# A change to a kernel

A Trainium2 kernel in Tile for eight cores. Each change is traced through the code before it is run; then its result is given, and at the end why.

## The inputs

From the reference program:

~~~python
D_MODEL = 1024
BATCH = 1
SEQ = 1024
DEPTH = 1
D_CONV = D_MODEL // 2
CONV_GROUPS = 8
CONV_WIDTH = 3
N_HEADS = 8
HEAD_DIM = 64
N_KV = 2
HPG = N_HEADS // N_KV
D_ATTN = N_HEADS * HEAD_DIM
D_MIX = D_CONV + D_ATTN
KV_DIM = N_KV * HEAD_DIM
CMP_LEN = 32
CMP_STRIDE = 16
CMP_HIDDEN = 2 * HEAD_DIM
SEL_LEN = 64
TOP_N = 16
WINDOW = 512
Q_BLOCK = 128
D_FF = -(-8 * D_MODEL // (3 * 256)) * 256
D_IN = 3 * D_CONV + D_ATTN + 6 * KV_DIM + 3 * N_HEADS
NEG = -1e30
FORCE = 1e9
kernel_name = "hybrid_conv_nsa_sandwich_adaln"
_drawn_inputs = setup_float32
def setup_float32(seed: int = 0) -> dict:
    key = jax.random.key(0)
    ks = jax.random.split(key, 24)
    f32 = jnp.float32
    L = DEPTH
    def nrm(k, shape, s):
        return jax.random.normal(k, shape, f32) * s
    def gain(k, shape):
        return 1.0 + 0.02 * jax.random.normal(k, shape, f32)
    return {
        "x": nrm(ks[0], (BATCH, SEQ, D_MODEL), 1.0),
        "c": nrm(ks[1], (BATCH, D_MODEL), 1.0),
        "w_mod": nrm(ks[2], (L, D_MODEL, 6 * D_MODEL), 0.5 * D_MODEL ** -0.5),
        "b_mod": nrm(ks[3], (L, 6 * D_MODEL), 0.01),
        "g_pre_mix": gain(ks[4], (L, D_MODEL)),
        "w_in": nrm(ks[5], (L, D_MODEL, D_IN), D_MODEL ** -0.5),
        "conv_w": nrm(ks[6], (L, CONV_WIDTH, D_CONV), CONV_WIDTH ** -0.5),
        "pos_cmp": nrm(ks[7], (L, CMP_LEN, HEAD_DIM), 0.1),
        "w_ck1": nrm(ks[8], (L, CMP_LEN, HEAD_DIM, CMP_HIDDEN), (CMP_LEN * HEAD_DIM) ** -0.5),
        "w_ck2": nrm(ks[9], (L, CMP_HIDDEN, HEAD_DIM), CMP_HIDDEN ** -0.5),
        "w_cv1": nrm(ks[10], (L, CMP_LEN, HEAD_DIM, CMP_HIDDEN), (CMP_LEN * HEAD_DIM) ** -0.5),
        "w_cv2": nrm(ks[11], (L, CMP_HIDDEN, HEAD_DIM), CMP_HIDDEN ** -0.5),
        "g_conv_out": gain(ks[12], (L, D_CONV)),
        "g_attn_out": gain(ks[13], (L, D_ATTN)),
        "w_out": nrm(ks[14], (L, D_MIX, D_MODEL), D_MIX ** -0.5),
        "g_post_mix": gain(ks[15], (L, D_MODEL)),
        "g_pre_ffn": gain(ks[16], (L, D_MODEL)),
        "w_gate": nrm(ks[17], (L, D_MODEL, D_FF), D_MODEL ** -0.5),
        "w_up": nrm(ks[18], (L, D_MODEL, D_FF), D_MODEL ** -0.5),
        "w_down": nrm(ks[19], (L, D_FF, D_MODEL), D_FF ** -0.5),
        "g_post_ffn": gain(ks[20], (L, D_MODEL)),
    }
def setup_float32(seed=0):
    import zlib
    import numpy as np
    out = dict(_drawn_inputs(seed))
    spreads = {}
    factors = {'b_mod': 3.569,
     'g_pre_mix': 6.708,
     'pos_cmp': 3.848,
     'g_conv_out': 28.447,
     'g_attn_out': 28.659,
     'g_post_mix': 8.0,
     'g_pre_ffn': 22.236,
     'g_post_ffn': 35.063}
    for name, (base, spread) in spreads.items():
        noise = np.random.default_rng([zlib.crc32(name.encode()), seed]).standard_normal(out[name].shape)
        drawn = base * np.exp(spread * noise) if base else spread * noise
        out[name] = __import__('jax').numpy.asarray(drawn.astype(out[name].dtype))
    for name, factor in factors.items():
        out[name] = (out[name] * factor).astype(out[name].dtype)
    return out
def setup_inputs():
    return {k: jnp.asarray(v).astype(jnp.bfloat16) for k, v in setup_float32(0).items()}
~~~

## The kernel

This version passes the check below. Parts that the changes do not touch are left out, as marked.

~~~python
from contextlib import ExitStack
import numpy as np
from concourse import mybir
import concourse.bass as bass
from concourse.libnrt import PhysicalAddress, logical_to_physical_core_id, get_dma_mask_from_physical
RG = [list(range(8))]
ALL = ("core_a", "core_b", "hbm")
NEGV = -1e30
F32 = mybir.dt.float32
BF = mybir.dt.bfloat16
FP = mybir.dt.float16
AF = mybir.ActivationFunctionType
OP = mybir.AluOpType
AX = mybir.AxisListType
# ... lines 15 to 25 left out
def _tables():
# ... lines 27 to 32 left out
    for h in range(8):
        sl = 2.0 ** -(h + 1)
# ... lines 35 to 50 left out
def _targets(arm):
    me = int(arm) % 128
    r = arm.logical % 8
    base = arm.logical - r
    def to(d):
        ph = logical_to_physical_core_id(base + d, 0)
        mask = 0xFFFF if d == r else get_dma_mask_from_physical(me, ph)
        return PhysicalAddress.from_phys(ph).pnc, mask
    def back(d):
        ph = logical_to_physical_core_id(base + d, 0)
        return 0xFFFF if d == r else get_dma_mask_from_physical(ph, me)
    return r, to, back
def kernel(tc, ins, outs):
    nc = tc.nc
    PE, ACT, DVE, POOL, SP = nc.tensor, nc.scalar, nc.vector, nc.gpsimd, nc.sync
    out = outs[0]
    aug_d = nc.inline_tensor(_tables())
    def after(i, *deps):
        for d in deps:
            tc.add_manual_dep(i.ins, d.ins.name,
                              mybir.DependencyInfo(mybir.DependencyClass.Sync, mybir.DependencyReason.DATA),
                              reason="pacing of the weight loads")
    with ExitStack() as st:
        wp = st.enter_context(tc.sbuf_pool(name="wp", bufs=1))
        ap = st.enter_context(tc.sbuf_pool(name="ap", bufs=1))
        wk = st.enter_context(tc.sbuf_pool(name="wk", bufs=2))
        pp = st.enter_context(tc.psum_pool(name="pp", bufs=3))
        po = st.enter_context(tc.psum_pool(name="po", bufs=1))
        st.enter_context(tc.manual_schedule())
        def ps(name, shape=(128, 512), dt=F32):
            return pp.tile(list(shape), dt, name=name, tag="ps")
        def ps2(name, tag):
            return po.tile([128, 8, 128], F32, name=name, tag=tag)
        def T(shape, dt, name, tag=None):
            return ap.tile(list(shape), dt, name=name, tag=tag or name)
        ACT.preload_act_table_set(LNEXP)
        cT = T([128, 1], BF, "cT")
        SP.dma_start(out=cT[:], in_=ins["c"][0, :].rearrange("(p o) -> p o", o=1))
        wm1 = wp.tile([128, 2048], BF, name="wm1", tag="wm1")
        SP.dma_start(out=wm1[:], in_=ins["w_mod"][0, :, 0:2048])
        xin = T([128, 1024], BF, "xin")
        SP.dma_start(out=xin[:], in_=ins["x"][0, :, :])
        vecr = T([100, 128], BF, "vecr")
        def vload(eng, nm, r0, n):
            eng.dma_start(out=vecr[r0:r0 + n, :], in_=ins[nm][0, :].rearrange("(r p) -> r p", p=128))
        vload(SP, "b_mod", 0, 48)
        vload(SP, "g_pre_mix", 48, 8)
        win_v = ins["w_in"][0].rearrange("(k p) n -> p k n", p=128)
        def wload(name, lo, hi, tag, gate=None):
            t = wp.tile([128, 8, hi - lo], BF, name=name, tag=tag)
            i = SP.dma_start(out=t[:], in_=win_v[:, :, lo:hi])
# ... lines 102 to 130 stand in the diff
            ACT.activation(dst, dst, AF.Exp, scale=-1.0)
            DVE.tensor_scalar(dst, dst, 1.0, None, OP.add)
            DVE.reciprocal(dst, dst)
        def rstd_of(ss, n, scale, name):
            r = wk.tile([128, n], F32, name="r_" + name)
            ACT.activation(r[:], ss, AF.Ln, scale=scale, bias=epsc[:])
            ACT.activation(r[:], r[:], AF.Exp, scale=-0.5)
            return r
        th = T([128, 1], F32, "th")
        sigmoid(th[:], cT[:])
        sT = T([128, 2], BF, "sT")
        DVE.tensor_tensor(th[:], th[:], cT[:], OP.mult)
        DVE.tensor_copy(sT[:, 0:1], th[:])
# ... lines 144 to 153 stand in the diff
            with tc.collective(replica_groups=RG, shared_outs=[sg[:]], sems=1) as cc:
                (s,) = cc.sems
                inc = cc.remote_dma_broadcast_einops(sg[:], sm[:], remote_sem=s, repeat="R p f -> S p R f")
                cc.wait_inc(s, inc, acquire=[sg[:]])
            return sg
        def mod_sum(sg, n, name):
# ... lines 160 to 190 stand in the diff
        A1 = T([128, 8], F32, "A1")
# ... lines 192 to 201 stand in the diff
        t4 = T([128, 8, 128], FP, "t4", "t4")
# ... lines 203 to 212 stand in the diff
        aff(cmq[:], zer8[:, :, 0:64], [[128, 8], [-16, 64]], -31, 1, OP.is_ge, NEGV)
        cmT = T([128, 8, 128], BF, "cmT", "cmT")
        aff(cmT[:], zer8[:], [[128, 8], [1, 128]], -31, -16, OP.is_ge, NEGV)
        POOL.memset(cmT[:, 0, 0:31], 0.0)
# ... lines 217 to 223 stand in the diff
        POOL.memset(vcs[:, 64:65], 1.0)
        hal = T([128, 9, 8], BF, "hal")
        POOL.memset(hal[:, 0, :], 0.0)
# ... lines 227 to 265 stand in the diff
        with tc.collective(replica_groups=RG, shared_outs=[recv[0:64], kcv[:], V[:]], sems=3) as cc:
            s1, s2, s3 = cc.sems
            i1 = cc.remote_dma_broadcast_einops(recv[0:64].rearrange("p a b c -> p a (b c)"),
                                                t1[:].rearrange("p a b c -> p a (b c)"), remote_sem=s1, rearrange=A2A)
            i2 = cc.remote_dma_broadcast_einops(kcv[:], t4[:], remote_sem=s2, rearrange=A2A)
            i3 = cc.remote_dma_broadcast_einops(V[:], t2[:], remote_sem=s3, rearrange=A2A)
# ... lines 272 to 281 stand in the diff
            dst = ps2(f"s1{b}", "s1a" if b == 1 else "s1b")
            if j not in nms:
                nms[j] = wk.tile([128, 3], FP, name="nm", bufs=5)
            first = None
            for c0 in range(0, n, 4):
                c1 = min(c0 + 4, n)
                mks = [(i, m_diag if lo + i == j else m_far) for i in range(c0, c1)
                       if lo + i == j or (b == 2 and lo + i == j - 4)]
                mm = PE.matmul(dst[:, c0:c1, :], qj, recv[:, lo + c0:lo + c1, b, :], start=True, stop=not mks)
# ... lines 291 to 356 stand in the diff
            ssy = wk.tile([128, 6], F32, name="ssy")
            eng.tensor_tensor(sq[:, 0:n, :], Yf[:, lo:hi, :], Yf[:, lo:hi, :], OP.mult)
            DVE.tensor_reduce(ssy[:, 0:n], sq[:, 0:n, :], AX.X, OP.add)
            r = rstd_of(ssy[:, 0:n], n, 1.0 / 64, f"a{n}")
            eng.tensor_tensor(ysend[:, lo:hi, :], Yf[:, lo:hi, :], r[:, :, None].broadcast_to([128, n, 64]), OP.mult)
        first_qk = p1_qk(7, 1)
        p1_qk(7, 2)
        cb = T([128, 2], F32, "cb")
        for b in (0, 1):
            pb = ps("pb")
            for l in range(32):
                PE.matmul(pb[:, 0:1], w1[64 * b:64 * b + 64, l, :], posT[64 * b:64 * b + 64, l:l + 1],
# ... lines 369 to 394 left out
        after(SP.dma_start(out=wm2[:], in_=ins["w_mod"][0, :, 2048:6144]), first_qk)
# ... lines 396 to 405 left out
        bs = T([128, 4, 128], BF, "bs")
        yc = T([128, 4, 128], F32, "yc")
        ysq = T([128, 4, 128], BF, "ysq")
        yT = T([128, 8, 128], BF, "yT")
        mh = T([128, 40], F32, "mh")
        def fill_mod():
# ... lines 412 to 415 left out
        def fill_c():
# ... lines 417 to 420 left out
        def fill_v():
            pvv = ps("pvv", (128, 4, 128))
            for i in range(4):
                proj(w_v, i * 128, pvv[:, i, :])
            DVE.tensor_tensor(z[:, :, 2:130], cs[:], pvv[:], OP.mult)
            DVE.tensor_copy(mh[:, 32:40].rearrange("p (a b) -> p a b", a=4), z[:, :, 128:130])
        def fill_b():
            pbb = ps("pbb", (128, 4, 128))
            for i in range(4):
                proj(w_b, i * 128, pbb[:, i, :])
            ACT.copy(bs[:], pbb[:])
# ... lines 432 to 493 stand in the diff
                for i in range(4):
                    dg = wk.tile([128, 128], BF, name="dg", bufs=4)
                    DVE.tensor_scalar(dg[:], ident, gc[:, hf * 4 + i:hf * 4 + i + 1], None, OP.mult)
                    PE.matmul(pg[:, i * 128:(i + 1) * 128], ones[:], dg[:], start=True, stop=True)
                ACT.copy(g[:, hf * 512:(hf + 1) * 512], pg[:])
            return g
        pym = ps2("pym", "s1a")
        pymv = [pym[:, 0:4, :].rearrange("p a b -> p (a b)"), pym[:, 4:8, :].rearrange("p a b -> p (a b)")]
# ... lines 502 to 516 stand in the diff
        FG = [(0, 4), (4, 4), (8, 3)]
        gv = ins["w_gate"][0].rearrange("(k p) n -> p k n", p=128)
        uv = ins["w_up"][0].rearrange("(k p) n -> p k n", p=128)
        dv = ins["w_down"][0].rearrange("(t p) d -> p t d", p=128)
        w_g, w_u, w_d = [], [], []
        def load_gu(i, gate=None):
            f0, n = FG[i]
            tg = wp.tile([128, 8, n * 128], BF, name=f"wg{i}", tag=f"wg{i}")
            tu = wp.tile([128, 8, n * 128], BF, name=f"wu{i}", tag=f"wu{i}")
            d = SP.dma_start(out=tg[:], in_=gv[:, :, f0 * 128:(f0 + n) * 128])
            if gate is not None:
                after(d, gate)
            SP.dma_start(out=tu[:], in_=uv[:, :, f0 * 128:(f0 + n) * 128])
# ... lines 530 to 539 stand in the diff
                DVE.tensor_tensor(t[:, sl], pys[hf], g[:, sl], OP.mult)
            s1_ = wk.tile([128, 1], F32, name="ss1")
            DVE.tensor_tensor(s1_[:], ss[:, 0:1], ss[:, 1:2], OP.add)
            r = rstd_of(s1_[:], 1, 1.0 / 1024, "p")
# ... lines 544 to 571 stand in the diff
            pu = ps("fu", (128, 2, 2, 128))
            n = len(ts)
            for w, p in ((w_g, pg), (w_u, pu)):
                for x, t in enumerate(ts):
                    wt, i = w[t // 4], t % 4
                    if t < 2:
# ... lines 578 to 598 stand in the diff
                    td = wp.tile([128, n, 1024], BF, name=f"wd{f0}", tag=tag)
                    SP.dma_start(out=td[:], in_=dv[:, f0:f0 + n, :])
                    for i in range(n):
# ... lines 602 to 650 stand in the diff
~~~

## The check

Each version is built for the chip and then run in the instruction-level simulator with its race detector on. The run must end, and the outputs must be finite and agree with the reference within bounds. A version can fail by a data race, a semaphore race, a deadlock, NaN or inf, wrong values, a read of memory that it has not written, or a refusal by the build. The simulator fills memory that was never written with NaN and refuses most reads of bytes that still belong to an earlier tile. Tile gives a tile its slot at its first write; tiles of one tag take their slots in the order in which the code first writes them, while other ready work may be reordered; a deadlock over slots is found when the kernel is built. The race detector takes semaphore waits and drains, with what follows from them, as order. Queue order serves between TensorE's matmuls and transposes, except in the row-tile case below; on another engine it does not order a compute instruction's write after an earlier compute instruction's read, whatever the distance. It also counts as data races, when nothing orders them, two engines on one PSUM bank and 32-partition quadrant, reads included; two matmuls from different row tiles of one tiling mode into one bank and quadrant; and two Pool instructions in which different Q7 cores both read or both write the same 16 partitions, the cores being counted from each operand's start partition. A wait on an engine's compute instruction covers its earlier compute instructions. Most reads of SBUF or PSUM bytes last written under another tensor's name are refused, padding included.

## Change 1, to the kernel above

~~~diff
--- before.py
+++ after.py
@@ -102,29 +102,21 @@
             if gate is not None:
                 after(i, gate)
             return t
-        w_q = wload("w_q", 1536, 2048, "wA")
-        vload(SP, "g_pre_ffn", 56, 8)
-        vload(SP, "g_post_mix", 64, 8)
-        vload(SP, "g_post_ffn", 72, 8)
-        vload(SP, "g_conv_out", 80, 4)
-        SP.dma_start(out=vecr[84:96, :], in_=ins["conv_w"][0].rearrange("w (r p) -> (w r) p", p=128))
-        vload(SP, "g_attn_out", 96, 4)
         posr = T([32, 2, 64], BF, "posr")
-        SP.dma_start(out=posr[:], in_=ins["pos_cmp"][0][:, None, :].broadcast_to([32, 2, 64]))
         ones = T([128, 128], BF, "ones")
         DVE.memset(ones[:], 1.0)
         epsc = T([128, 1], F32, "epsc")
         DVE.memset(epsc[:], EPS)
         onef = T([128, 1], F32, "onef")
         DVE.memset(onef[:], 1.0)
-        zer = T([128, 128], BF, "zer")
+        zer = T([128, 512], BF, "zer")
         DVE.memset(zer[:], 0.0)
         identb = T([128, 128], BF, "identb")
         ident = identb[:]
         identf = T([128, 128], FP, "identf")
         def aff(dst, src, pattern, base, cm, op, fill):
             POOL.affine_select(dst, src, pattern, op, fill, base=base, channel_multiplier=cm)
-        aff(ident, zer[:], [[-1, 128]], 0, 1, OP.not_equal, 1.0)
+        aff(ident, zer[:, 0:128], [[-1, 128]], 0, 1, OP.not_equal, 1.0)
         DVE.tensor_copy(identf[:], ident)
         def sigmoid(dst, src, scale=1.0):
             DVE.tensor_scalar(dst, src, scale, -80.0, OP.mult, OP.max)
@@ -144,10 +136,11 @@
         DVE.tensor_tensor(sT[:, 1:2], th[:], sT[:, 0:1], OP.subtract)
         def mod_mm(w, n, name):
             p = ps("p" + name)
-            for i in range(n):
-                PE.matmul(p[:, 2 * i:2 * i + 2], w[:, i * 128:(i + 1) * 128], sT[:], start=True, stop=True)
+            for x in range(n):
+                mm = PE.matmul(p[:, 2 * x:2 * x + 2], w[:, x * 128:(x + 1) * 128], sT[:], start=True, stop=True)
+                i = i if x else mm
             sm = T([128, n], F32, "sm" + name)
-            i = DVE.tensor_reduce(sm[:], p[:, 0:2 * n].rearrange("p (n t) -> p n t", t=2), AX.X, OP.add)
+            DVE.tensor_reduce(sm[:], p[:, 0:2 * n].rearrange("p (n t) -> p n t", t=2), AX.X, OP.add)
             return sm, i
         def mod_gather(sm, n, name):
             sg = T([128, 8, n], F32, "sg" + name)
@@ -160,31 +153,55 @@
             mo = T([128, n], F32, "mo" + name)
             DVE.tensor_reduce(mo[:], sg[:].rearrange("p r f -> p f r"), AX.X, OP.add)
             return mo
-        sm1, sm1i = mod_mm(wm1, 16, "m1")
+        def warm(n):
+            p = ps("warm")
+            for i in range(n):
+                PE.matmul(p[:], zer[:, 0:128], zer[:], start=True, stop=True)
+        sm1, mm1i = mod_mm(wm1, 16, "m1")
+        w_q = wload("w_q", 1536, 2048, "wA", gate=mm1i)
         sg1 = mod_gather(sm1, 16, "m1")
-        w_kv = wload("w_kv", 2048, 2840, "wE", gate=sm1i)
+        w_kv = wload("w_kv", 2048, 2840, "wE")
         pid = SP.partition_id()
-        recv = T([71, 8, 3, 128], FP, "recv")
+        recv = T([128, 8, 3, 128], FP, "recv")
+        DVE.memset(recv[64:128], 0.0)
         SP.dma_start(out=recv[64:71].rearrange("p a b c -> p (a b c)"),
                      in_=aug_d[bass.ds(pid, 1), :, 0:3072].rearrange("a p f -> (a p) f"))
-        kc = T([71, 128], FP, "kc")
+        kc = T([128, 128], FP, "kc")
+        DVE.memset(kc[:], 0.0)
         SP.dma_start(out=kc[64:71, :], in_=aug_d[bass.ds(pid, 1), :, 3072:3200].rearrange("a p f -> (a p) f"))
+        w1 = wp.tile([128, 32, 128], BF, name="w1", tag="w1")
+        SP.dma_start(out=w1[0:64], in_=ins["w_ck1"][0].rearrange("l d h -> d l h"))
+        SP.dma_start(out=w1[64:128], in_=ins["w_cv1"][0].rearrange("l d h -> d l h"))
+        vecr2 = T([44, 128], BF, "vecr2")
+        def vload2(nm, r0, n):
+            SP.dma_start(out=vecr2[r0:r0 + n, :], in_=ins[nm][0, :].rearrange("(r p) -> r p", p=128))
+        SP.dma_start(out=posr[:], in_=ins["pos_cmp"][0][:, None, :].broadcast_to([32, 2, 64]))
+        vload2("g_pre_ffn", 0, 8)
+        vload2("g_post_mix", 8, 8)
+        vload2("g_post_ffn", 16, 8)
+        vload2("g_conv_out", 24, 4)
+        SP.dma_start(out=vecr2[28:40, :], in_=ins["conv_w"][0].rearrange("w (r p) -> (w r) p", p=128))
+        vload2("g_attn_out", 40, 4)
+        w2 = T([128, 2, 64], BF, "w2")
+        SP.dma_start(out=w2[:, 0, :], in_=ins["w_ck2"][0])
+        SP.dma_start(out=w2[:, 1, :], in_=ins["w_cv2"][0])
         junk = T([128, 1024], BF, "junk")
         ss0 = T([128, 1], F32, "ss0")
         ACT.activation(junk[:], xin[:], AF.Square, accum_out=ss0[:])
         rx = rstd_of(ss0[:], 1, 1.0 / 1024, "x")
         xn = T([128, 1024], FP, "xn")
         DVE.tensor_scalar(xn[:], xin[:], rx[:], None, OP.mult)
-        ptx = ps("ptx", (128, 8, 128), FP)
-        for i in range(8):
-            PE.transpose(ptx[:, i, :], xn[:, i * 128:(i + 1) * 128], identf[:])
+        def transpose8(src):
+            pts = [ps("ptx", (128, 8, 128), FP), ps("ptx", (128, 8, 128), FP)]
+            for i in range(8):
+                PE.transpose(pts[i // 4][:, i % 4, :], src[:, i * 128:(i + 1) * 128], identf[:])
+            return pts
+        ptx = transpose8(xn)
+        warm(8)
         pv = ps("pv", (128, 1024), BF)
-        PE.transpose(pv[:, 0:100], vecr[:], ident[0:100, 0:100])
-        PE.transpose(pv[:, 128:160], posr[:].rearrange("p a b -> p (a b)"), ident[0:32, 0:32])
-        vec = T([128, 100], F32, "vec")
-        DVE.tensor_copy(vec[:], pv[:, 0:100])
-        posT = T([128, 32], BF, "posT")
-        DVE.tensor_copy(posT[:], pv[:, 128:160])
+        PE.transpose(pv[:, 0:56], vecr[0:56, :], ident[0:56, 0:56])
+        vec = T([128, 56], F32, "vec")
+        DVE.tensor_copy(vec[:], pv[:, 0:56])
         mo1 = mod_sum(sg1, 16, "m1")
         mc1 = T([128, 16], F32, "mc1")
         DVE.tensor_tensor(mc1[:], mo1[:], vec[:, 0:16], OP.add)
@@ -192,10 +209,10 @@
         DVE.scalar_tensor_tensor(A1[:], mc1[:, 8:16], 1.0, vec[:, 48:56], OP.add, OP.mult)
         def evac_T(dst, pt, A, B):
             for i in range(8):
-                if i % 2 == 0:
-                    DVE.tensor_scalar(dst[:, i, :], pt[:, i, :], A[:, i:i + 1], B[:, i:i + 1], OP.mult, OP.add)
+                if i < 4:
+                    DVE.tensor_scalar(dst[:, i, :], pt[0][:, i, :], A[:, i:i + 1], B[:, i:i + 1], OP.mult, OP.add)
                 else:
-                    ACT.activation(dst[:, i, :], pt[:, i, :], AF.Identity, scale=A[:, i:i + 1], bias=B[:, i:i + 1])
+                    ACT.activation(dst[:, i, :], pt[1][:, i - 4, :], AF.Identity, scale=A[:, i:i + 1], bias=B[:, i:i + 1])
         hT = T([128, 8, 128], FP, "hT")
         evac_T(hT, ptx, A1, mc1[:, 0:8])
         t1 = T([64, 8, 3, 128], FP, "t1", "t1")
@@ -203,10 +220,10 @@
         t2 = T([128, 8, 133], BF, "t2")
         masks = T([128, 4, 128], BF, "masks")
         m_diag, m_far, mT_diag, mT_far = [masks[:, i, :] for i in range(4)]
-        aff(m_diag, zer[:], [[-1, 128]], 0, 1, OP.is_ge, NEGV)
-        aff(m_far, zer[:], [[1, 128]], 0, -1, OP.is_gt, NEGV)
-        aff(mT_diag, zer[:], [[1, 128]], 0, -1, OP.is_ge, NEGV)
-        aff(mT_far, zer[:], [[-1, 128]], 0, 1, OP.is_gt, NEGV)
+        aff(m_diag, zer[:, 0:128], [[-1, 128]], 0, 1, OP.is_ge, NEGV)
+        aff(m_far, zer[:, 0:128], [[1, 128]], 0, -1, OP.is_gt, NEGV)
+        aff(mT_diag, zer[:, 0:128], [[1, 128]], 0, -1, OP.is_ge, NEGV)
+        aff(mT_far, zer[:, 0:128], [[-1, 128]], 0, 1, OP.is_gt, NEGV)
         cmq = T([128, 8, 64], BF, "cmq", "cmq")
         zer8 = T([128, 8, 128], BF, "zer8", "x2")
         POOL.memset(zer8[:], 0.0)
@@ -217,7 +234,6 @@
         anyv = T([128, 1], F32, "anyv")
         aff(anyv[:], onef[:], [[1, 1]], -31, 1, OP.is_ge, 0.0)
         aff(cmq[:, 0, :], cmq[:, 0, :], [[0, 64]], -31, 1, OP.is_ge, 0.0)
-        POOL.memset(kc[0:64, :], 0.0)
         POOL.memset(t2[:, :, 64:65], 1.0)
         POOL.memset(t2[:, :, 129:130], 1.0)
         vcs = T([64, 65], BF, "vcs")
@@ -227,39 +243,44 @@
         def proj(w, c0, dst):
             for k in range(8):
                 PE.matmul(dst, w[:, k, c0:c0 + 128], hT[:, k, :], start=(k == 0), stop=(k == 7))
-        pq = ps("pq", (128, 4, 128))
+        pq = ps2("pq", "s1a")
         for i in range(4):
-            proj(w_q, i * 128, pq[:, i, :])
-            ACT.mul(t1[:, 2 * i, 0, :], pq[0:64, i, :], 0.125)
-            DVE.tensor_scalar(t1[:, 2 * i + 1, 0, :], pq[64:128, i, :], 0.125, None, OP.mult)
+            proj(w_q, i * 128, pq[:, 2 * i - i % 2, :])
+            if i % 2:
+                for half in (0, 1):
+                    src, dst = pq[64 * half:64 * half + 64, 4 * (i // 2):4 * (i // 2) + 2, :], t1[:, 2 * i - 2 + half:2 * i + 2:2, 0, :]
+                    if i == 1:
+                        ACT.mul(dst, src, 0.125)
+                    else:
+                        DVE.tensor_scalar(dst, src, 0.125, None, OP.mult)
         def rep(src):
             return src[:, None, :].broadcast_to([64, 4, 128])
-        pk = ps("pk", (128, 4, 128))
-        for b, c0 in ((0, 256), (1, 512)):
-            proj(w_kv, c0, pk[:, b, :])
-            DVE.tensor_copy(t1[:, 0:4, b + 1, :], rep(pk[0:64, b, :]))
-            ACT.copy(t1[:, 4:8, b + 1, :], rep(pk[64:128, b, :]))
-        pk2 = ps("pk2", (128, 4, 128))
-        for b, c0 in ((0, 0), (1, 128)):
-            proj(w_kv, c0, pk2[:, b, :])
-            DVE.tensor_copy(t4[64 * b:64 * b + 64, 0:4, :], rep(pk2[0:64, b, :]))
-            ACT.copy(t4[64 * b:64 * b + 64, 4:8, :], rep(pk2[64:128, b, :]))
-        pvs = ps("pvs", (128, 2, 152))
+        warm(6)
+        pk = ps2("pk", "s1b")
+        for b, c0, eng in ((0, 256, DVE.tensor_copy), (1, 512, ACT.copy)):
+            p = pk[:, 4 * b, :]
+            proj(w_kv, c0, p)
+            eng(t1[:, 0:4, b + 1, :], rep(p[0:64]))
+            eng(t1[:, 4:8, b + 1, :], rep(p[64:128]))
+        for b, c0, eng in ((0, 0, DVE.tensor_copy), (1, 128, ACT.copy)):
+            p = ps("pk2")[:, 0:128]
+            proj(w_kv, c0, p)
+            eng(t4[64 * b:64 * b + 64, 0:4, :], rep(p[0:64]))
+            eng(t4[64 * b:64 * b + 64, 4:8, :], rep(p[64:128]))
+        pvs = [ps("pvs"), ps("pvw")]
         for b, c0, n in ((1, 640, 152), (0, 384, 128)):
             for k in range(8):
-                PE.matmul(pvs[:, b, 0:n], hT[:, k, :], w_kv[:, k, c0:c0 + n], start=(k == 0), stop=(k == 7))
+                PE.matmul(pvs[b][:, 0:n], hT[:, k, :], w_kv[:, k, c0:c0 + n], start=(k == 0), stop=(k == 7))
         gth = T([128, 24], F32, "gth")
-        sigmoid(gth[:], pvs[:, 1, 128:152])
+        sigmoid(gth[:], pvs[1][:, 128:152])
+        warm(4)
+        pv2 = ps("pv2", (128, 1024), BF)
+        PE.transpose(pv2[:, 0:32], posr[:].rearrange("p a b -> p (a b)"), ident[0:32, 0:32])
+        PE.transpose(pv2[:, 32:76], vecr2[:], ident[0:44, 0:44])
         for b, eng in ((1, ACT.copy), (0, DVE.tensor_copy)):
             eng(t2[:, :, 65 * b:65 * b + 64].rearrange("p (g n) f -> p g n f", g=2),
-                pvs[:, b, 0:128].rearrange("p (g f) -> p g f", g=2)[:, :, None, :].broadcast_to([128, 2, 4, 64]))
-        t2i = DVE.tensor_copy(t2[:, :, 130:133], gth[:].rearrange("p (h c) -> p h c", c=3))
-        w1 = wp.tile([128, 32, 128], BF, name="w1", tag="w1")
-        after(SP.dma_start(out=w1[0:64], in_=ins["w_ck1"][0].rearrange("l d h -> d l h")), t2i)
-        SP.dma_start(out=w1[64:128], in_=ins["w_cv1"][0].rearrange("l d h -> d l h"))
-        w2 = T([128, 2, 64], BF, "w2")
-        SP.dma_start(out=w2[:, 0, :], in_=ins["w_ck2"][0])
-        SP.dma_start(out=w2[:, 1, :], in_=ins["w_cv2"][0])
+                pvs[b][:, 0:128].rearrange("p (g f) -> p g f", g=2)[:, :, None, :].broadcast_to([128, 2, 4, 64]))
+        DVE.tensor_copy(t2[:, :, 130:133], gth[:].rearrange("p (h c) -> p h c", c=3))
         kcv = T([128, 8, 128], FP, "kcv", "kcv")
         V = T([128, 8, 133], BF, "V")
         A2A = "R p S f -> S p R f"
@@ -272,10 +293,17 @@
             cc.wait_inc(s1, i1, acquire=[recv[0:64]])
             cc.wait_inc(s2, i2, acquire=[kcv[:]])
             cc.wait_inc(s3, i3, acquire=[V[:]])
-        nms = {}
+        posT = T([128, 32], BF, "posT")
+        DVE.tensor_copy(posT[:], pv2[:, 0:32])
+        vc2 = T([128, 44], F32, "vc2")
+        DVE.tensor_copy(vc2[:], pv2[:, 32:76])
+        cdiag = T([128, 12, 128], BF, "cdiag")
+        for i in range(12):
+            POOL.tensor_scalar(cdiag[:, i, :], ident, vc2[:, 28 + i:29 + i], None, OP.mult)
+        nms, S1 = {}, {}
         def lo_of(b, j):
             return 0 if b == 1 else max(0, j - 4)
-        def p1_qk(j, b):
+        def p1_qk(j, b, with_c=False):
             qj = recv[:, j, 0, :]
             lo = lo_of(b, j)
             n = j + 1 - lo
@@ -291,66 +319,71 @@
                 first = first or mm
                 for x, (i, mk) in enumerate(mks):
                     PE.matmul(dst[:, i, :], ident, mk, start=False, stop=(x == len(mks) - 1))
+            if b == 2:
+                S1[j] = dst
+            red_c = p1_c(j) if with_c else None
             DVE.tensor_reduce(nms[j][:, b:b + 1], dst[:, 0:n, :].rearrange("p a b -> p (a b)"), AX.X, OP.max, negate=True)
+            if red_c:
+                red_c()
             return first
-        def p1_c(j):
+        def p1_c(j, own_bank=False):
             qj = recv[:, j, 0, :]
-            pc_ = ps("s1c")
+            pc_ = ps("s1c")[:, 0:128] if own_bank else S1[j][:, 5, :]
             PE.matmul(pc_[:, 0:63], qj, kc[:, 0:63], start=True, stop=False)
             PE.matmul(pc_[:, 0:63], ident, cmq[:, j, 0:63], start=False, stop=True)
-            DVE.tensor_reduce(nms[j][:, 0:1], pc_[:, 0:63], AX.X, OP.max, negate=True)
+            return lambda: DVE.tensor_reduce(nms[j][:, 0:1], pc_[:, 0:63], AX.X, OP.max, negate=True)
         def put_m(j):
             pn = ps("pn", (128, 1024), FP)
             PE.transpose(pn[0:3, 0:128], nms[j][:], identf[:])
             DVE.tensor_copy(recv[64:67, j, 0, :], pn[0:3, 0:128])
         Yf = T([128, 8, 64], F32, "Yf")
         ysend = T([128, 8, 64], BF, "ysend")
-        def p2(j, extra):
+        units = []
+        for j in range(7, -1, -1):
+            tiles = [(0, 0)] + [(b, i) for b in (1, 2) for i in range(lo_of(b, j), j + 1)]
+            units += [(j, x, tiles[x:x + 4], x + 4 >= len(tiles)) for x in range(0, len(tiles), 4)]
+        es, os_ = {}, {}
+        def score(g):
+            j, _, u, _ = units[g]
             qj = recv[:, j, 0, :]
-            o = po.tile([128, 3, 65], F32, name="o", tag="o")
-            tiles = [(0, 0)] + [(b, i) for b in (1, 2) for i in range(lo_of(b, j), j + 1)]
-            units = [tiles[x:x + 4] for x in range(0, len(tiles), 4)]
-            es = []
-            def score(u):
-                p = ps("s2", (128, 4, 128))
-                e = wk.tile([128, 4, 128], BF, name="e", bufs=5)
-                for x, (b, i) in enumerate(u):
-                    if b == 0:
-                        lhsT, mk = kc[:], cmT[:, j, :]
-                    else:
-                        lhsT = recv[:, i, b, :]
-                        mk = mT_diag if i == j else (mT_far if b == 2 and i == j - 4 else None)
-                    PE.matmul(p[:, x, :], lhsT, qj, start=True, stop=(mk is None))
-                    if mk is not None:
-                        PE.matmul(p[:, x, :], ident, mk, start=False, stop=True)
-                ACT.activation(e[:, 0:len(u), :], p[:, 0:len(u), :], AF.Exp)
-                es.append(e)
-            def sums(n):
-                for x, (b, i) in enumerate(units[n]):
-                    if b == 0:
-                        PE.matmul(o[:, 0, :], es[n][0:63, x, :], vcs[0:63, :], start=True, stop=True)
-                    else:
-                        PE.matmul(o[:, b, :], es[n][:, x, :], V[:, i, 65 * b - 65:65 * b], start=(i == lo_of(b, j)),
-                                  stop=(i == j))
-            score(units[0])
-            for n in range(len(units)):
-                if n + 1 < len(units):
-                    score(units[n + 1])
-                for f in extra[n:n + 1] if n < len(units) - 1 else extra[n:]:
-                    f()
-                sums(n)
+            p = ps("s2", (128, 4, 128))
+            e = wk.tile([128, 4, 128], BF, name="e", bufs=4)
+            for x, (b, i) in enumerate(u):
+                if b == 0:
+                    lhsT, mk = kc[:], cmT[:, j, :]
+                else:
+                    lhsT = recv[:, i, b, :]
+                    mk = mT_diag if i == j else (mT_far if b == 2 and i == j - 4 else None)
+                PE.matmul(p[:, x, :], lhsT, qj, start=True, stop=(mk is None))
+                if mk is not None:
+                    PE.matmul(p[:, x, :], ident, mk, start=False, stop=True)
+            ACT.activation(e[:, 0:len(u), :], p[:, 0:len(u), :], AF.Exp)
+            es[g] = e
+        def sums(g):
+            j, x0, u, last = units[g]
+            if x0 == 0:
+                os_[j] = po.tile([128, 3, 65], F32, name="o", tag="o")
+            o = os_[j]
+            for x, (b, i) in enumerate(u):
+                if b == 0:
+                    PE.matmul(o[:, 0, :], es[g][0:63, x, :], vcs[0:63, :], start=True, stop=True)
+                else:
+                    PE.matmul(o[:, b, :], es[g][:, x, :], V[:, i, 65 * b - 65:65 * b], start=(i == lo_of(b, j)),
+                              stop=(i == j))
+            if last:
+                osb = wk.tile([128, 3, 65], F32, name="osb")
+                ACT.copy(osb[:], o[:])
+                combine(j, osb, DVE if j == 0 else POOL)
+        def combine(j, osb, eng):
             co = wk.tile([128, 3], F32, name="co")
-            DVE.reciprocal(co[:], o[:, :, 64])
-            osb = wk.tile([128, 3, 64], F32, name="osb")
-            ACT.copy(osb[:], o[:, :, 0:64])
-            return co, osb
-        def combine(j, co, osb, eng):
+            DVE.reciprocal(co[:], osb[:, :, 64])
             eng.tensor_tensor(co[:], co[:], V[:, j, 130:133], OP.mult)
             if j == 0:
                 eng.tensor_tensor(co[:, 0:1], co[:, 0:1], anyv[:], OP.mult)
-            eng.tensor_tensor(osb[:], osb[:], co[:, :, None].broadcast_to([128, 3, 64]), OP.mult)
-            eng.tensor_tensor(osb[:, 0, :], osb[:, 0, :], osb[:, 1, :], OP.add)
-            eng.tensor_tensor(Yf[:, j, :], osb[:, 0, :], osb[:, 2, :], OP.add)
+            ow = osb[:, :, 0:64]
+            eng.tensor_tensor(ow, ow, co[:, :, None].broadcast_to([128, 3, 64]), OP.mult)
+            eng.tensor_tensor(osb[:, 0, 0:64], osb[:, 0, 0:64], osb[:, 1, 0:64], OP.add)
+            eng.tensor_tensor(Yf[:, j, :], osb[:, 0, 0:64], osb[:, 2, 0:64], OP.add)
         def ynorm(lo, hi, eng):
             n = hi - lo
             sq = wk.tile([128, 6, 64], F32, name="sq")
@@ -432,62 +465,64 @@
         mg = T([128, 9, 40], F32, "mg")
         POOL.memset(mg[:, 0, :], 0.0)
         pidp = POOL.partition_id()
+        pidv = DVE.partition_id()
         def gather_mh():
             with tc.collective(replica_groups=RG, shared_outs=[mg[:, 1:9, :]], sems=1) as cc:
                 (s,) = cc.sems
                 inc = cc.remote_dma_broadcast_einops(mg[:, 1:9, :], mh[:], remote_sem=s, repeat="R p f -> S p R f")
                 cc.wait_inc(s, inc, acquire=[mg[:, 1:9, :]])
-        def cw(v0):
-            return vec[:, v0:v0 + 4][:, :, None].broadcast_to([128, 4, 128])
-        tmp = T([128, 4, 128], F32, "ctmp")
-        def conv_taps():
             POOL.tensor_copy(z[:, :, 0:2], mg[:, bass.ds(pidp, 1), 32:40].rearrange("p o (a b) -> p (o a) b", a=4))
-            POOL.tensor_tensor(yc[:], z[:, :, 0:128], cw(84), OP.mult)
-            POOL.tensor_tensor(tmp[:], z[:, :, 1:129], cw(88), OP.mult)
-            POOL.tensor_tensor(yc[:], yc[:], tmp[:], OP.add)
-            POOL.tensor_tensor(tmp[:], z[:, :, 2:130], cw(92), OP.mult)
-            POOL.tensor_tensor(yc[:], yc[:], tmp[:], OP.add)
-        p1_c(7)
-        p1_c(6)
+        p1_c(7, True)()
+        p1_c(6, True)()
         put_m(7)
-        fills = {5: fill_mod, 4: fill_c, 3: fill_v}
-        for j in range(7, -1, -1):
-            extra = []
-            if j >= 2:
-                extra = [lambda j=j: p1_qk(j - 2, 1), lambda j=j: p1_qk(j - 2, 2), lambda j=j: p1_c(j - 2)]
-            if j >= 1:
-                extra.append(lambda j=j: put_m(j - 1))
-            if j in fills:
-                extra.append(fills[j])
-            co, osb = p2(j, extra)
-            combine(j, co, osb, DVE if j == 0 else POOL)
-            if j == 2:
-                gather_mh()
+        put_m(6)
+        work = {5: [fill_mod], 4: [fill_c], 3: [fill_v]}
+        todo = []
+        LAG = 2
+        for g in range(len(units) + LAG):
+            if g < len(units):
+                j, x0, _, _ = units[g]
+                if x0 == 0:
+                    if j >= 2:
+                        todo += [lambda j=j: p1_qk(j - 2, 1), lambda j=j: p1_qk(j - 2, 2, True)]
+                    if j <= 5:
+                        put_m(j)
+                    todo += work.get(j, [])
+                score(g)
+            if todo:
+                todo.pop(0)()
+            if g >= LAG:
+                sums(g - LAG)
+                if units[g - LAG][0] == 2 and units[g - LAG][3]:
+                    gather_mh()
         fill_b()
         ynorm(2, 8, POOL)
         ynorm(0, 2, DVE)
-        yr = T([128, 8, 64], BF, "yr")
+        yr = T([128, 8, 64], BF, "yr", "cmq")
         with tc.collective(replica_groups=RG, shared_outs=[yr[:]], sems=1) as cc:
             (s,) = cc.sems
             inc = cc.remote_dma_broadcast_einops(yr[:], ysend[:], remote_sem=s, rearrange=A2A)
-            conv_taps()
             cc.wait_inc(s, inc, acquire=[yr[:]])
-        DVE.tensor_tensor(yc[:], yc[:], bs[:], OP.mult)
-        DVE.tensor_tensor(ysq[:], yc[:], yc[:], OP.mult)
+        pz = ps("pz", (128, 4, 128))
+        for i in range(4):
+            for w in range(3):
+                PE.matmul(pz[:, i, :], cdiag[:, 4 * w + i, :], z[:, i, w:w + 128], start=(w == 0), stop=(w == 2))
+        DVE.tensor_tensor(yc[:], pz[:], bs[:], OP.mult)
+        ACT.activation(ysq[:], yc[:], AF.Square)
         pcs = ps("pcs")
         for i in range(4):
             PE.matmul(pcs[:, 0:128], ones[:], ysq[:, i, :], start=(i == 0), stop=(i == 3))
         rc = rstd_of(pcs[:, 0:128], 128, 1.0 / 512, "c")
         for i in range(4):
-            DVE.scalar_tensor_tensor(yT[:, i, :], yc[:, i, :], vec[:, 80 + i:81 + i], rc[:], OP.mult, OP.mult)
+            DVE.scalar_tensor_tensor(yT[:, i, :], yc[:, i, :], vc2[:, 24 + i:25 + i], rc[:], OP.mult, OP.mult)
         mc2 = T([128, 32], F32, "mc2")
         DVE.tensor_reduce(mc2[:], mg[:, 1:9, 0:32].rearrange("p r f -> p f r"), AX.X, OP.add)
         DVE.tensor_tensor(mc2[:], mc2[:], vec[:, 16:48], OP.add)
         A2 = T([128, 8], F32, "A2")
-        DVE.scalar_tensor_tensor(A2[:], mc2[:, 16:24], 1.0, vec[:, 56:64], OP.add, OP.mult)
+        DVE.scalar_tensor_tensor(A2[:], mc2[:, 16:24], 1.0, vc2[:, 0:8], OP.add, OP.mult)
         def bcast_g(n, m0, v0):
             gc = T([128, 8], F32, f"gc{n}")
-            DVE.tensor_tensor(gc[:], mc2[:, m0:m0 + 8], vec[:, v0:v0 + 8], OP.mult)
+            DVE.tensor_tensor(gc[:], mc2[:, m0:m0 + 8], vc2[:, v0:v0 + 8], OP.mult)
             g = T([128, 1024], BF, f"G{n}", ("G0", "cmT")[n])
             for hf in (0, 1):
                 pg = ps("pg")
@@ -502,15 +537,17 @@
         for k in range(4):
             for hf in (0, 1):
                 PE.matmul(pymv[hf], yT[:, k, :], w_o[0][:, k, hf * 512:(hf + 1) * 512], start=(k == 0), stop=False)
+        G0 = bcast_g(0, 0, 8)
+        G1 = bcast_g(1, 24, 16)
         pa = ps("pa", (128, 8, 128), BF)
         yrf = yr[:].rearrange("p h d -> p (h d)")
         for i in range(4):
             first_y = PE.transpose(pa[:, i, :], yrf[:, i * 128:(i + 1) * 128], ident)
         for i in range(4):
             if i % 2:
-                ACT.activation(yT[:, 4 + i, :], pa[:, i, :], AF.Identity, scale=vec[:, 96 + i:97 + i])
+                ACT.activation(yT[:, 4 + i, :], pa[:, i, :], AF.Identity, scale=vc2[:, 40 + i:41 + i])
             else:
-                DVE.tensor_scalar(yT[:, 4 + i, :], pa[:, i, :], vec[:, 96 + i:97 + i], None, OP.mult)
+                DVE.tensor_scalar(yT[:, 4 + i, :], pa[:, i, :], vc2[:, 40 + i:41 + i], None, OP.mult)
         for hf in (0, 1):
             for k in range(4):
                 PE.matmul(pymv[hf], yT[:, 4 + k, :], w_o[1][:, k, hf * 512:(hf + 1) * 512], start=False, stop=(k == 3))
@@ -530,10 +567,9 @@
             w_g.append(tg)
             w_u.append(tu)
         load_gu(0, first_y)
-        G0 = bcast_g(0, 0, 64)
-        def post(pys, g, base, dst):
+        def post(pys, g, base, dst, ss_next=None):
             ss = wk.tile([128, 2], F32, name="ss2")
-            t = T([128, 1024], F32, "pt")
+            t = T([128, 1024], F32, "pt", "pt")
             for hf in (0, 1):
                 sl = slice(hf * 512, (hf + 1) * 512)
                 ACT.activation(junk[:, sl], pys[hf], AF.Square, accum_out=ss[:, hf:hf + 1])
@@ -544,28 +580,36 @@
             for hf in (0, 1):
                 sl = slice(hf * 512, (hf + 1) * 512)
                 DVE.scalar_tensor_tensor(dst[:, sl], t[:, sl], r[:], base[:, sl], OP.mult, OP.add)
+                if ss_next is not None:
+                    ACT.activation(junk[:, sl], dst[:, sl], AF.Square, accum_out=ss_next[:, hf:hf + 1])
         x1 = T([128, 1024], F32, "x1")
-        post(pymv, G0, xin, x1)
-        ss3 = T([128, 1], F32, "ss3")
-        ACT.activation(junk[:], x1[:], AF.Square, accum_out=ss3[:])
-        rx2 = rstd_of(ss3[:], 1, 1.0 / 1024, "x")
-        DVE.tensor_scalar(xn[:], x1[:], rx2[:], None, OP.mult)
-        pt2 = ps("ptx", (128, 8, 128), FP)
-        for i in range(8):
-            PE.transpose(pt2[:, i, :], xn[:, i * 128:(i + 1) * 128], identf[:])
+        ss3 = T([128, 2], F32, "ss3")
+        post(pymv, G0, xin, x1, ss3)
+        warm(8)
+        ss4 = T([128, 1], F32, "ss4")
+        DVE.tensor_tensor(ss4[:], ss3[:, 0:1], ss3[:, 1:2], OP.add)
+        rx2 = rstd_of(ss4[:], 1, 1.0 / 1024, "x")
+        DVE.tensor_scalar(xn[:, 0:512], x1[:, 0:512], rx2[:], None, OP.mult)
+        ACT.mul(xn[:, 512:1024], x1[:, 512:1024], rx2[:])
+        pt2 = transpose8(xn)
         h2 = T([128, 2, 8, 128], FP, "h2", "recv")
         evac_T(h2[:, 0], pt2, A2, mc2[:, 8:16])
+        def pair_arms():
+            for arm in tc.SwitchCoreId([mybir.EngineType.Pool], n=128):
+                r, to, back = _targets(arm)
+                yield arm, r, to, back
         with tc.collective(replica_groups=RG, shared_outs=[h2[:, 1]], sems=1, stream="h2") as cc:
             (s,) = cc.sems
-            for arm in tc.SwitchCoreId([mybir.EngineType.Pool], n=128):
-                r, to, back = _targets(arm)
+            for arm, r, to, back in pair_arms():
                 pnc, mask = to(r ^ 1)
                 cc.remote_dma_fused([bass.RemoteDMATransfer(
                     dma_engine_mask=mask, src=bass.Src(h2[:, 0]),
                     dst=bass.Dst(h2[:, 1], rid=arm.pa.rid, pnc=pnc, write_sem=s.sem))])
                 cc.wait_inc(s, bin(back(r ^ 1)).count("1"), acquire=[h2[:, 1]])
         ACT.preload_act_table_set("silu_and_others")
+        warm(6)
         fT = T([128, 11, 2, 128], BF, "fT", "t1")
+        par = pidv % 2
         ffirst = []
         def ffn_tiles(ts):
             pg = ps("fg", (128, 2, 2, 128))
@@ -578,21 +622,23 @@
                         for b in (0, 1):
                             for k in range(8):
                                 mm = PE.matmul(p[:, x, b, :], wt[:, k, i * 128:(i + 1) * 128], h2[:, b, k, :],
-                                          start=(k == 0), stop=(k == 7))
+                                               start=(k == 0), stop=(k == 7))
                                 if b == 1:
                                     ffirst.append(mm)
                     else:
                         for k in range(8):
                             PE.matmul(p[:, x, :, :], wt[:, k, i * 128:(i + 1) * 128], h2[:, :, k, :],
                                       start=(k == 0), stop=(k == 7))
-            sg = wk.tile([128, 2, 256], F32, name="sg")
-            ACT.activation(sg[:, 0:n, :], pg[:, 0:n].rearrange("p a b c -> p a (b c)"), AF.Silu)
-            DVE.tensor_tensor(fT[:, ts[0]:ts[0] + n].rearrange("p a b c -> p a (b c)"), sg[:, 0:n, :],
-                              pu[:, 0:n].rearrange("p a b c -> p a (b c)"), OP.mult)
+            sg = wk.tile([128, 2, 2, 128], F32, name="sg")
+            ACT.activation(sg[:, 0:n], pg[:, 0:n], AF.Silu)
+            t0 = ts[0]
+            for b in (0, 1):
+                slot = par if b == 0 else 1 - par
+                DVE.tensor_tensor(fT[:, t0:t0 + n, bass.ds(slot, 1), :].rearrange("p t o q -> p t (o q)"),
+                                  sg[:, 0:n, b, :], pu[:, 0:n, b, :], OP.mult)
         for t in range(0, 10, 2):
             ffn_tiles([t, t + 1])
             if t == 0:
-                G1 = bcast_g(1, 24, 72)
                 load_gu(1, ffirst[0])
                 load_gu(2)
                 for (f0, n), tag in zip(FG, ("wC", "wD", "w1")):
@@ -602,49 +648,67 @@
                         w_d.append(td[:, i, :])
         ffn_tiles([10])
         ACT.preload_act_table_set(LNEXP)
-        fsend = T([128, 1024], BF, "fsend", "kcv")
-        frecv = T([128, 1024], BF, "frecv", "t4")
-        pdo = ps2("pdo", "s1a")
-        pdm = ps2("pdm", "s1b")
-        def halves(p):
-            return [p[:, 0:4, :].rearrange("p a b -> p (a b)"), p[:, 4:8, :].rearrange("p a b -> p (a b)")]
-        pdov, pdmv = halves(pdo), halves(pdm)
-        for hf in (0, 1):
-            for t in range(11):
-                PE.matmul(pdov[hf], fT[:, t, 1, :], w_d[t][:, hf * 512:(hf + 1) * 512], start=(t == 0), stop=(t == 10))
-            (ACT.copy if hf else DVE.tensor_copy)(fsend[:, hf * 512:(hf + 1) * 512], pdov[hf])
-        with tc.collective(replica_groups=RG, shared_outs=[frecv[:]], sems=1, stream="fr") as cc:
-            (s,) = cc.sems
-            for arm in tc.SwitchCoreId([mybir.EngineType.Pool], n=128):
-                r, to, back = _targets(arm)
-                pnc, mask = to(r ^ 1)
-                cc.remote_dma_fused([bass.RemoteDMATransfer(
-                    dma_engine_mask=mask, src=bass.Src(fsend[:]),
-                    dst=bass.Dst(frecv[:], rid=arm.pa.rid, pnc=pnc, write_sem=s.sem))])
-                cc.wait_inc(s, bin(back(r ^ 1)).count("1"), acquire=[frecv[:]])
-        for hf in (0, 1):
-            for t in range(11):
-                PE.matmul(pdmv[hf], fT[:, t, 0, :], w_d[t][:, hf * 512:(hf + 1) * 512], start=(t == 0), stop=False)
-            PE.matmul(pdmv[hf], ident, frecv[:, hf * 512:(hf + 1) * 512], start=False, stop=True)
-        x2 = T([128, 1024], BF, "x2", "x2")
-        post(pdmv, G1, x1, x2)
         ov = out[0].rearrange("(r p) f -> p r f", p=128)
-        ogs = []
-        for hf, tag in enumerate(("wA", "wB")):
-            og = wp.tile([128, 8, 512], BF, name=f"og{hf}", tag=tag)
-            POOL.memset(og[:], 0.0)
-            ogs.append(og)
-        with tc.collective(replica_groups=RG, shared_outs=[og[:] for og in ogs], sems=2, stream="og") as cc:
-            for arm in tc.SwitchCoreId([mybir.EngineType.Pool], n=128):
-                r, to, back = _targets(arm)
-                pnc, mask = to(0)
+        x2 = []
+        pend = []
+        def down(b):
+            pd = ps2(f"pd{b}", "s1a" if b == 0 else "s1b")
+            pdv = [pd[:, 0:4, :].rearrange("p a b -> p (a b)"), pd[:, 4:8, :].rearrange("p a b -> p (a b)")]
+            fs = T([128, 1024], BF, f"fsend{b}", ("kcv", "xn")[b])
+            fr = T([128, 1024], BF, f"frecv{b}", ("t4", "t2")[b])
+            if b == 0:
+                DVE.memset(fr[:], 0.0)
+            else:
+                POOL.memset(fr[:], 0.0)
+            for hf in (0, 1):
+                sl = slice(hf * 512, (hf + 1) * 512)
+                for t in range(11):
+                    PE.matmul(pdv[hf], fT[:, t, b, :], w_d[t][:, sl], start=(t == 0), stop=(t == 10))
+                if hf == 0:
+                    for f in pend:
+                        f()
+                    pend.clear()
+                (ACT.copy if hf else DVE.tensor_copy)(fs[:, sl], pdv[hf])
+            with tc.collective(replica_groups=RG, shared_outs=[fr[:]], sems=1, stream=f"fr{b}") as cc:
+                (s,) = cc.sems
+                for arm, r, to, back in pair_arms():
+                    if r % 2 != b:
+                        pnc, mask = to(r ^ 1)
+                        cc.remote_dma_fused([bass.RemoteDMATransfer(
+                            dma_engine_mask=mask, src=bass.Src(fs[:]),
+                            dst=bass.Dst(fr[:], rid=arm.pa.rid, pnc=pnc, write_sem=s.sem))])
+                    else:
+                        cc.wait_entry_barrier(synchronizes=[])
+                        cc.wait_inc(s, bin(back(r ^ 1)).count("1"), acquire=[fr[:]])
+            def finish():
                 for hf in (0, 1):
-                    cc.remote_dma_fused([bass.RemoteDMATransfer(
-                        dma_engine_mask=mask, src=bass.Src(x2[:, hf * 512:(hf + 1) * 512]),
-                        dst=bass.Dst(ogs[hf][:, r, :], rid=arm.pa.rid, pnc=pnc, write_sem=cc.sems[hf].sem))])
-                if r == 0:
-                    for hf in (0, 1):
-                        cc.wait_inc(cc.sems[hf], sum(bin(back(d)).count("1") for d in range(8)), acquire=[ogs[hf][:]])
-        for hf in (0, 1):
-            for i, eng in ((0, SP), (1, ACT)):
-                eng.dma_start(out=ov[:, 4 * i:4 * i + 4, hf * 512:(hf + 1) * 512], in_=ogs[hf][:, 4 * i:4 * i + 4, :])
+                    sl = slice(hf * 512, (hf + 1) * 512)
+                    PE.matmul(pdv[hf], ident, fs[:, sl], start=True, stop=False)
+                    PE.matmul(pdv[hf], ident, fr[:, sl], start=False, stop=True)
+                xo = T([128, 1024], BF, f"xo{b}", ("x2", "yc")[b])
+                post(pdv, G1, x1, xo)
+                og = wp.tile([128, 4, 1024], BF, name=f"og{b}", tag=("wA", "wB")[b])
+                with tc.collective(replica_groups=RG, shared_outs=[og[:]], sems=2, stream=f"og{b}") as cc:
+                    for arm, r, to, back in pair_arms():
+                        if r % 2 == b:
+                            pnc, mask = to(0)
+                            for hf in (0, 1):
+                                sl = slice(hf * 512, (hf + 1) * 512)
+                                cc.remote_dma_fused([bass.RemoteDMATransfer(
+                                    dma_engine_mask=mask, src=bass.Src(xo[:, sl]),
+                                    dst=bass.Dst(og[:, r // 2, sl], rid=arm.pa.rid, pnc=pnc, write_sem=cc.sems[hf].sem))])
+                        else:
+                            cc.wait_entry_barrier(synchronizes=[])
+                        if r == 0:
+                            for hf in (0, 1):
+                                cc.wait_inc(cc.sems[hf], sum(bin(back(d)).count("1") for d in range(b, 8, 2)),
+                                            acquire=[og[:, :, hf * 512:(hf + 1) * 512]])
+                for hf in (0, 1):
+                    for i, eng in ((0, SP), (1, ACT)):
+                        eng.dma_start(out=ov[:, 4 * i + b:4 * i + b + 3:2, hf * 512:(hf + 1) * 512],
+                                      in_=og[:, 2 * i:2 * i + 2, hf * 512:(hf + 1) * 512])
+            pend.append(finish)
+        down(0)
+        down(1)
+        for f in pend:
+            f()
~~~

### Trace

1. Hunks in order.
- Loads: `w_q` gated on `mm1i`; vectors move to `vecr2` (44 rows); `zer` grows to 512 columns.
- `mod_mm` returns the first matmul; `warm` writes tag "ps".
- `recv` and `kc` grow to 128 partitions, with memsets; `transpose8` uses two banks.
- `pq` goes to s1a, `pk` to s1b, and `pvs` becomes two tiles.
- `cdiag` replaces the Pool taps; `p1_c` moves into `S1[j][:, 5, :]`.
- `units`, `todo` and LAG 2 replace `p2`; `osb` widens to 65.
- `yr` takes tag "cmq"; G0/G1 move earlier; `ss3` is split.
- `fT` slots are chosen by core parity.
- The tail becomes `down(0)`/`down(1)`, with `fs`, `fr`, `xo` and `og` per parity; the `og` memsets go.

2. `mod_mm`: at x=0, `i = i if x else mm` takes `mm`, so `i` is bound; later trips keep it. Closed.

3. PSUM total: "ps" 3 banks, s1a 2, s1b 2, o 1 (780 bytes, padded). That is 8 banks, exactly full. `ptx` is 8*128*2 = 2048 bytes, one bank each; `pq` and `pk` are 4096 bytes, two banks.

4. Can the "ps" order stall? Two `ptx` tiles stay live until `evac_T`, `warm` takes the third slot, and `pv` needs a fourth. The warm tile has no reader, so it frees after its matmuls, before `pv`. Later `pvs[1]`, `pvs[0]` and the warm tile occupy three; `pv2` again follows the freed warm tile. No cycle.

5. `recv[64:128]` and `kc[:]` are zeroed under their own names before the DMA into rows 64:71. `recv[0:64]` comes from the collective and `kc[0:64]` starts as zero. A 128-row contraction therefore adds zeros in rows 71..127. The removed `POOL.memset(kc[0:64, :], 0.0)` is covered by the wider DVE one.

6. `pq` indices `2 * i - i % 2`: 0, 1, 4, 5. At i=1 ACT reads 0:2 (bank 0) and writes heads half, half+2. At i=3 DVE reads 4:6 (bank 1) and writes heads 4+half, 6+half. Banks differ, shapes are [64,2,128] on both sides.

7. Does `pc_ = S1[j][:, 5, :]` damage scores? Branch 2 has n at most 5, so blocks 0..4; block 5 is in bank 1. Its `start=True` clears that bank's bits, but block 4's group has already ended, and the Trainium skill's PSUM page says only bits are cleared, not data. The DVE reduce of `dst` is emitted after these matmuls, so Tile orders the same-bank pair. The later reduce of `pc_` is also on DVE.

8. Work order. Units per j from 7 down: 14, 13, 12, 11, 9, 7, 5, 3 tiles give 4, 4, 3, 3, 3, 2, 2, 1. Queued items: 2, 2, 3, 3, 3, 2, 0, 0, one popped per unit. Every queue empties within its own j, so `p1_qk(j)` and its reduces precede `put_m(j)` two blocks later. `fill_v` (j=3) precedes `gather_mh` (after j=2's last sums). `e` has 4 buffers with LAG 2: at most 3 live.

9. Convolution: `cdiag[:, 4 * w + i, :]` uses column 28+4w+i, matching the "(w r) p" rows of `vecr2`. `z[:, :, 0:2]` is written in `gather_mh` by Pool before the matmuls. The tile `z` is created in omitted lines, so its dtype cannot be checked. The other offsets agree: 0 pre_ffn, 8 post_mix, 16 post_ffn, 24 conv_out, 40 attn_out.

10. Shared tags: `yr` and `cmq` are both 1024 bytes per partition; `fr1` 2048 in t2 (2128); `xo1` 2048 in yc; `h2` 4096 in recv (6144). All fit.

11. Parity: own block b=0 goes to slot `par`, the partner's to `1 - par`, so slot b holds the block whose rank parity is b. `down(b)` multiplies slot b; cores with `r % 2 != b` send `fs` and the owner waits. In `finish` all cores read `fr`; the nonreceivers have it from `DVE.memset` or `POOL.memset`, under that name. The owner's `x1` is the right residual; others compute an unused finite `xo`.

12. Gather to core 0: owners send to `og[:, r // 2, sl]`, and core 0 waits for d in b, b+2, b+4, b+6. Output rows `4 * i + b` and +2 read `2 * i` and +1: consistent. Core 0 with b=1 sends nothing but takes `wait_entry_barrier` and both waits. No wait lacks a sender.

13. Who writes `og` on cores 1 to 7? The removed lines were `POOL.memset(og[:], 0.0)` for both tiles. In the new code `og` is made by `wp.tile([128, 4, 1024], BF, name=f"og{b}", tag=("wA", "wB")[b])`, with no local write. Every remote write has `pnc, mask = to(0)`, so it lands on core 0 alone. The waits are under `if r == 0`.

14. Who reads it? The closing loop `eng.dma_start(out=ov[...], in_=og[...])` stands outside any arm, so all eight cores issue four loads from `og` per parity. On core 1, `og0` in slot wA still holds bytes last written by the `w_q` load. That is a read of bytes last written under another tensor's name. Could `shared_outs=[og[:]]` supply the contents? It declares the destination; no printed line puts data there on cores 1..7. By contrast `fr` receives an explicit memset for precisely its nonreceiving cores.

15. Is anything earlier certain? Dynamic `bass.ds(slot, 1)` writes on `fT` are DVE accesses with a DVE register from `pidv`. Removing the memset also removes a local WAR on slot wA, though w_q's readers finished long before and the entry barrier guards core 0. No earlier fault stands.

16. Forecast: the arithmetic, slots and semaphores trace cleanly. The certain fault comes at the end: on seven cores the output DMA reads an `og` that nothing there has written, holding old weight bytes. The refusal should come at the first such DMA, from `og0`. The unseen dtype of `z` is a lesser risk.

Verdict before the run: it reads memory that it has not written, or goes out of bounds (chance of passing: 17 in 100).

### Result

The version read memory that it had not written, or went out of bounds.

~~~text
concourse.bass_interp.WorkerFailure: Worker process crashed during simulation: 2 (exit code 1), 4 (exit code 1), 5 (exit code 1), 6 (exit code 1), 8 (exit code 1)
Worker 2 raised RuntimeError: Attempt to read data for sbuf tensor og0_2180 (id: 183) accessed memory that's potentially conflicting with
- w_q_165 (line 100, id: 20)
(The other workers' errors are in this exception's `raised`, and on stderr.)
~~~

## Trying a fix

Steps 13 and 14 found this fault: og0_2180 (id 183) is the tile read, and w_q_165 (id 20), whose line 100 is the `wp.tile` call in `wload`, is the earlier tile of slot wA. `og1` in wB needs the same local write.

~~~diff
--- before.py
+++ after.py
@@ -689,4 +689,5 @@
                 post(pdv, G1, x1, xo)
                 og = wp.tile([128, 4, 1024], BF, name=f"og{b}", tag=("wA", "wB")[b])
+                POOL.memset(og[:], 0.0)
                 with tc.collective(replica_groups=RG, shared_outs=[og[:]], sems=2, stream=f"og{b}") as cc:
                     for arm, r, to, back in pair_arms():
~~~

The memset writes all 8192 bytes per partition under the names `og0` and `og1` on every core, so the four output loads per parity find written bytes. It stands before the collective that shares `og`, as the memsets of `fr` do, so the remote writes to core 0 should follow it. No space or semaphore count changes. The risk is a race or wrong values in the parity tail, which the refusal may have hidden. Chance of passing: 77 in 100.

The patched version passed the check.

The pass confirms that every core now has bytes under the names `og0` and `og1` before the output DMAs read them. The memset cures the fault; cores 1 to 7 now copy zeros. It gives up the part of the change that dropped these fills, and puts a Pool write between `post` and the collective in each `finish`. No run tested the memset of `og1` alone, and the patched version was not run on a chip.

## Why change 1 failed

Most reads of SBUF or PSUM bytes last written under another tensor's name are refused, this DMA's read of `og0` among them; the rule comes from the check. What a remote write puts into core 0's buffer gives the other cores nothing, so each of those cores, if it runs the output DMA, needs a local write under that buffer's name first. Before the change, `POOL.memset(og[:], 0.0)` supplied it on every core.

On a chip those cores would copy stale weight bytes into their own `out`. Whether that harms a result depends on whether their `out` is used, which the printed lines do not show; core 0's rows all arrive by remote writes.

The trace in hindsight. The forecast was right, and steps 13 and 14 decided it.

Step 4 is loosely worded in "`pv` needs a fourth" slot: there are three, and `pv`, the fourth tile counted from the first `ptx`, takes the one that the warm tile frees, as the step then says. Its conclusion, that there is no cycle, holds: the patched version keeps this order and builds.

Step 9 left the dtype of `z` open because its creation is left out, and step 15 left the `fT` writes lightly checked. The patched version passes with both, which settles them for the check.

To carry over. When a change removes a fill of a remotely written buffer, check on each core the bytes of the buffer that no remote write brings there: if the core still runs code that reads them, some local write under that name must come first.
